# A change to a kernel

A Trainium2 kernel in raw Bass. Each change is traced through the code before it is run; then its result is given, and at the end why.

## The inputs

From the reference program:

~~~python
D_MODEL = 1024
BATCH = 1
SEQ = 512
DEPTH = 2
N_META = 16
D_FF = 2816
NORM_EPS = 1e-6
NEG_INF = -1e30
SWA_Q_HEADS = 8
SWA_KV_HEADS = 2
SWA_HEAD_DIM = 64
SWA_WINDOW = 128
SWA_BLOCK = 128
REL_BUCKETS = 32
REL_MAX_DIST = 128
SWA_Q_DIM = SWA_Q_HEADS * SWA_HEAD_DIM
SWA_KV_DIM = SWA_KV_HEADS * SWA_HEAD_DIM
DN_HEADS = 4
DN_HEAD_DIM = 128
DN_DIM = DN_HEADS * DN_HEAD_DIM
DN_CONV = 4
DN_CHUNK = 64
GLA_HEADS = 4
GLA_KEY_DIM = D_MODEL // 2
GLA_VAL_DIM = D_MODEL
GLA_GATE_RANK = 16
GLA_GATE_NORM = 16.0
GLA_CHUNK = 64
N_EVEN = (DEPTH + 1) // 2
N_ODD = DEPTH // 2
EVEN_IN_SIZES = (SWA_Q_DIM, SWA_KV_DIM, SWA_KV_DIM, DN_DIM, DN_DIM, DN_DIM, DN_DIM, DN_HEADS, DN_HEADS)
EVEN_IN_DIM = sum(EVEN_IN_SIZES)
EVEN_MIX_DIM = SWA_Q_DIM + DN_DIM
ODD_IN_SIZES = (GLA_KEY_DIM, GLA_KEY_DIM, GLA_VAL_DIM, GLA_VAL_DIM, GLA_GATE_RANK)
ODD_IN_DIM = sum(ODD_IN_SIZES)
kernel_name = "hybrid_swa_deltanet_gla_macaron"
_drawn_inputs = setup_inputs
def setup_inputs(seed: int = 0) -> dict:
    key = jax.random.key(seed)
    ks = jax.random.split(key, 24)
    f32 = jnp.float32
    def nrm(k, shape, fan_in):
        return jax.random.normal(k, shape, f32) * fan_in ** -0.5
    dt = jnp.exp(jax.random.uniform(ks[10], (N_EVEN, DN_HEADS), f32) * (math.log(0.1) - math.log(0.001))
                 + math.log(0.001))
    return {
        "x": jax.random.normal(ks[0], (BATCH, SEQ, D_MODEL), f32),
        "meta_tokens": jax.random.normal(ks[1], (N_META, D_MODEL), f32),
        "norm_w": 1.0 + 0.02 * jax.random.normal(ks[2], (DEPTH, 6, D_MODEL), f32),
        "ffn_w_gate": nrm(ks[3], (DEPTH, 2, D_MODEL, D_FF), D_MODEL),
        "ffn_w_up": nrm(ks[4], (DEPTH, 2, D_MODEL, D_FF), D_MODEL),
        "ffn_w_down": nrm(ks[5], (DEPTH, 2, D_FF, D_MODEL), D_FF),
        "rel_bias_table": 0.5 * jax.random.normal(ks[6], (REL_BUCKETS, SWA_Q_HEADS), f32),
        "even_w_in": nrm(ks[7], (N_EVEN, D_MODEL, EVEN_IN_DIM), D_MODEL),
        "even_conv_w": nrm(ks[8], (N_EVEN, DN_CONV, 3 * DN_DIM), DN_CONV),
        "swa_sinks": jax.random.normal(ks[9], (N_EVEN, SWA_Q_HEADS), f32),
        "dn_a_log": jnp.log(jax.random.uniform(ks[11], (N_EVEN, DN_HEADS), f32, 1.0, 16.0)),
        "dn_dt_bias": dt + jnp.log(-jnp.expm1(-dt)),
        "dn_norm_w": 1.0 + 0.02 * jax.random.normal(ks[12], (N_EVEN, DN_HEAD_DIM), f32),
        "even_w_out": nrm(ks[13], (N_EVEN, EVEN_MIX_DIM, D_MODEL), EVEN_MIX_DIM),
        "odd_w_in": nrm(ks[14], (N_ODD, D_MODEL, ODD_IN_DIM), D_MODEL),
        "gla_w_gate_up": nrm(ks[15], (N_ODD, GLA_GATE_RANK, GLA_KEY_DIM), GLA_GATE_RANK),
        "gla_b_gate": 0.1 * jax.random.normal(ks[16], (N_ODD, GLA_KEY_DIM), f32),
        "gla_norm_w": 1.0 + 0.02 * jax.random.normal(ks[17], (N_ODD, GLA_VAL_DIM // GLA_HEADS), f32),
        "odd_w_out": nrm(ks[18], (N_ODD, GLA_VAL_DIM, D_MODEL), GLA_VAL_DIM),
    }
def setup_inputs(seed=0):
    import zlib
    import numpy as np
    out = dict(_drawn_inputs(seed))
    spreads = {}
    factors = {'swa_sinks': 4.274, 'dn_norm_w': 3.105, 'gla_norm_w': 5.699}
    for name, (base, spread) in spreads.items():
        noise = np.random.default_rng([zlib.crc32(name.encode()), seed]).standard_normal(out[name].shape)
        drawn = base * np.exp(spread * noise) if base else spread * noise
        out[name] = __import__('jax').numpy.asarray(drawn.astype(out[name].dtype))
    for name, factor in factors.items():
        out[name] = (out[name] * factor).astype(out[name].dtype)
    return out
~~~

## The kernel

This version passes the check below. Parts that the changes do not touch are left out, as marked.

~~~python
from contextlib import ExitStack
import numpy as np
import concourse.bass as bass
from concourse import mybir
ACT = mybir.ActivationFunctionType
ALU = mybir.AluOpType
AX = mybir.AxisListType
F32 = mybir.dt.float32
F32R = mybir.dt.float32r
P = 128
META = 16
SEQ = 512
TOK = META + SEQ
GATES_OUT = 6
KEYS_FROM = 14
D = 1024
DT = D // P
FF = 2816
FT = FF // P
FH = FT // 2
# ... lines 21 to 24 left out
QH, KVH, HD = 8, 2, 64
GRP = QH // KVH
NBLK = SEQ // P
DH = 4
CONV = 4
GH = 4
CH = 64
RING = 4
# ... lines 33 to 38 stand in the diff
RANK = 16
DN_DIM = 128
CONST_LOADS = 11
SCALAR_LOADS = 6
VEC_ROWS = CONV * 3 * DH + 4 + 2 + 1
HALF = TOK // 2
# ... lines 45 to 48 left out
SELF_N = 2 * META - 1
V_BAND, V_NEAR, V_FAR, V_SELF = 0, BAND_N, BAND_N + META_N, BAND_N + 2 * META_N
V_ALL = V_SELF + SELF_N
# ... lines 52 to 76 left out
        cols = first + np.arange(len(rel))
# ... lines 78 to 92 left out
    def __init__(self, kind, layer, slots, cols, before, ffn=None):
        self.kind, self.layer, self.slots, self.cols, self.ffn = kind, layer, slots, cols, ffn
# ... lines 95 to 99 left out
        self.x0 = before["x"]
        self.a0 = before["a"]
        before["slots"] += slots
        if kind in ("gu", "in"):
# ... lines 104 to 106 left out
        self.split = kind in ("down", "out")
# ... lines 108 to 118 left out
class Norm:
    def __init__(self, layer, post, pre, half, cols, before, pair, sum_pair):
        self.post_col = None if post is None else (6 * layer + post) * DT
        self.pre_col = None if pre is None else (6 * layer + pre) * DT
        self.half, self.cols, self.pair = half, cols, pair
        self.split = post is not None
        self.sum_pair = sum_pair
        self.copy_pair = (pair + RING - 1) % RING
        self.t0 = META if cols == TAIL else 0
        self.f0, self.h0, self.x0 = before["f"], before["h"], before["x"]
# ... lines 129 to 135 left out
    def count(self, phase, before):
        if phase is not None:
            before["f"] += phase.early
            before["sq"] += phase.early
            before["added"] += phase.early if self.split else DT - 1
        if not self.split:
            before["h"] += DT
        if self.pre_col is not None:
            before["x"] += 2 * DT if self.split else DT
            if not self.split:
                before["sq"] += DT
                before["added"] += DT
        if self.split:
            before["h"] += 2 * DT
            before["part"] += 2
            before["late"] += 2 * phase.late
            before["late_added"] += 2 * (phase.late - 1)
            before["made"] += phase.late
class Mix:
    def __init__(self, layer, x0, evac0, slots):
        self.layer, self.x0, self.evac0, self.slots = layer, x0, evac0, slots
# ... lines 157 to 163 left out
        phase = steps[-1][1] if post is not None else None
# ... lines 165 to 172 left out
        cols = FULL
# ... lines 174 to 205 left out
    for at, (kind, step) in enumerate(steps):
# ... lines 207 to 215 left out
class Core:
    def __init__(self, nc, ctx, steps):
        self.nc, self.steps = nc, steps
        self.phases = [s for kind, s in steps if kind == "dense"]
        def sb(name, shape, dt=F32):
            return ctx.enter_context(nc.sbuf_tensor(name, shape, dt))
        def sem(name):
            return ctx.enter_context(nc.semaphore(name))
# ... lines 224 to 230 left out
        self.ident = sb("ident", [P, P])
        self.ones = sb("ones", [P, P])
        self.norm_cols = sb("norm_cols", [P, 12 * DT])
        self.vec_cols = sb("vec_cols", [P, 64])
# ... lines 235 to 238 left out
        self.x_hl = sb("x_hl", [P, 2, DT, TOK], F32R)
        self.arena = (nc.sbuf_base + 31) // 32 * 32
        self.acts = sb("acts", [P, 2, FT, TOK], F32R)
        self.psum = ctx.enter_context(nc.psum_tensor("psum", [P, 8, 512], F32))
        self.f_down = self.at("f_down", [P, DT, TOK], self.x_at)
        self.f_mix = self.at("f_mix", [P, DT, TOK], self.arena)
        at = self.arena
# ... lines 246 to 250 left out
        self.rows_x = rows_at("rows_x", P, NBLK * D)
        self.rows_meta = rows_at("rows_meta", META, D)
        self.rows_norm = rows_at("rows_norm", 12 * DT, P)
        self.rows_vec = rows_at("rows_vec", VEC_ROWS, P)
        self.table = rows_at("table", BUCKETS + 1, QH)
        self.bucket_hot = rows_at("bucket_hot", BUCKETS + 1, V_ALL)
        self.bias_row = rows_at("bias_row", QH, V_ALL)
        self.rows_x = self.rows_x[:].rearrange("p (b d) -> p b d", b=NBLK)
# ... lines 259 to 262 left out
        self.w_lo = sem("w_lo")
        self.slot_used = sem("slot_used")
# ... lines 265 to 273 left out
        self.root_ready = sem("root_ready")
        self.rinv_ready = sem("rinv_ready")
        self.table_set = sem("table_set")
        self.h_new = sem("h_new")
        self.x_hi = sem("x_hi")
        self.x_lo = sem("x_lo")
        self.consts_in = sem("consts_in")
        self.vectors_in = sem("vectors_in")
        self.consts_set = sem("consts_set")
        self.cols_ready = sem("cols_ready")
# ... lines 284 to 289 stand in the diff
        self.h_right = sem("h_right")
        self.weight_in = sem("weight_in")
        self.rows_made = sem("rows_made")
# ... lines 293 to 316 left out
        self.sem = sem
# ... lines 318 to 321 left out
    def at(self, name, shape, offset, dt=F32):
# ... lines 323 to 337 left out
class Slot:
    def __init__(self, phase, i, u, off=0):
        self.i, self.u, self.off = i, u, off
        self.base = phase.slot0 + u + off
        self.local = i * RING + (u + off)
        self.ring = self.base % RING
        self.stage = self.base % 2
        self.pair = self.ring
        self.peeled = isinstance(i, int)
        self.bank = None
        if phase.mix is not None and self.peeled:
            self.pair = shared_pair(phase, self.local)
        self.twice = phase.twice
    def count(self, lag=0):
        return self.i * RING + (self.base + 1 - lag)
    def landed(self):
        first = self.base + RING * (self.i if self.peeled else 1)
        twice = [g for g in self.twice if g <= first and g % 2 == self.stage]
        return self.i * (16 * RING // 2) + 16 * (self.base // 2 + 1 + len(twice))
def walk(core, phase, engine, step, ahead=0, between=None, late=False):
# ... lines 358 to 362 left out
    slots = phase.slots - (RING if late else 0)
# ... lines 364 to 377 left out
def split_hi(core, act, slot, kind):
    act.wait_ge(core.w_landed[slot.stage], slot.landed())
    if not slot.peeled or slot.count() > RING:
        act.wait_ge(core.slot_used, slot.count(RING))
    act.activation(weights(core.w_hl[:, slot.ring, 0, :], *kind), weights(core.stage[:, slot.stage, :], *kind),
                   ACT.Copy).then_inc(core.w_hi, 1)
def split_lo(core, dve, slot, kind):
    dve.wait_ge(core.w_hi, slot.count())
    dve.tensor_tensor(weights(core.w_hl[:, slot.ring, 1, :], *kind), weights(core.stage[:, slot.stage, :], *kind),
                      weights(core.w_hl[:, slot.ring, 0, :].bitcast(F32), *kind), ALU.subtract).then_inc(core.w_lo, 1)
def split_ahead(core, engine, half, phase, i, u):
    slot = Slot(phase, i, u, AHEAD)
    g = phase.slot0 + (i * RING if isinstance(i, int) else RING) + u + AHEAD
    kind = core.slot_kind(g)
# ... lines 392 to 398 stand in the diff
            walk(core, phase, sp, lambda i, u, ph=phase: load_slot(core, sp, a, ph, i, u))
    for b in range(NBLK):
        for half in range(2):
            cols = slice(half * ROW_HALF, (half + 1) * ROW_HALF)
# ... lines 403 to 410 stand in the diff
    if phase.kind == "rows":
        rows = a["ffn_w_down"][phase.layer, phase.ffn][bass.ds(slot.local * P, P), :]
        sp.dma_start(dst[:, 0:D], rows).then_inc(core.w_landed[slot.stage], 16)
        return
    if phase.kind == "gu":
        w = (a["ffn_w_up"] if u % 2 else a["ffn_w_gate"])[phase.layer, phase.ffn]
        col, n, rows = (i * 2 + u // 2) * P, P, w
    elif phase.kind == "down":
        w = a["ffn_w_down"][phase.layer, phase.ffn]
        half = u % 2
        col, n, rows = (i * 2 + u // 2) * P, P, w[half * FH * P:(half + 1) * FH * P]
    else:
        rows = {("in", 0): a["even_w_in"], ("in", 1): a["odd_w_in"],
                ("out", 0): a["even_w_out"], ("out", 1): a["odd_w_out"]}[phase.kind, phase.layer][0]
        col, n = slot.local * P, P
        if slot.peeled:
            col = phase.tile(slot.local) * P
        elif phase.kind == "in":
            col = (slot.local - phase.lead) * P
# ... lines 430 to 432 left out
    dst = weights(dst, tiles, n)
    if phase.kind == "in" and phase.layer == 0 and slot.peeled and slot.local < QH // KVH:
        src = rows[:, 0:QH * HD].rearrange("(k p) (g h d) -> h p k g d", p=P, g=KVH, d=HD)[slot.local]
        dst = dst.rearrange("p k (g d) -> p k g d", g=KVH)
        for g in range(KVH):
            sp.dma_start(dst[:, :, g, :], src[:, :, g, :]).then_inc(core.w_landed[slot.stage], 16)
        return
    src = rows[:, bass.ds(col, n)].rearrange("(k p) n -> p k n", p=P)
    sp.dma_start(dst, src).then_inc(core.w_landed[slot.stage], 16)
def products(core, pe, phase, slot, kt, w_tile, moving, first, last):
    for b, (t0, n) in enumerate(halves(phase.cols)):
        out = core.psum[:, 2 * slot.out_pair + b if slot.bank is None else slot.bank, 0:n]
        for part, moved in ((0, 0), (0, 1), (1, 0)):
            lhs = core.w_hl[:, slot.ring, part, w_tile * P:(w_tile + 1) * P]
            op = pe.matmul(out, lhs, moving[:, moved, kt, t0:t0 + n], start=first and part + moved == 0,
                           stop=last and part == 1)
    return op
def part_products(core, pe, phase, slot, kt, w_tile, moving, part, bank, first, last):
    t0, n = parts(phase.cols)[part]
    at = part * n if phase.cols == TAIL and phase.kind in ("gu", "in") else 0
    out = core.psum[:, bank, at:at + n]
    for side, moved in ((0, 0), (0, 1), (1, 0)):
# ... lines 455 to 478 left out
def part_sums(core, pe, norm, part):
    k, L = core, norm.phase.late
    t0, _ = parts(norm.cols)[part]
    bank = factor_bank(norm, part)
    pe.wait_ge(k.part_added, norm.late_added0 + (part + 1) * (L - 1))
    pe.wait_ge(k.part_sq, norm.late0 + (part + 1) * L)
    for side, buf in enumerate((k.sq_sum, k.t_up)):
        for c in range(norm.blocks):
            first = t0 + c * norm.block
# ... lines 488 to 493 left out
    t0, n = parts(norm.cols)[part]
# ... lines 495 to 500 left out
    t0, n = parts(norm.cols)[part]
    pe.wait_ge(k.part_h_added, (norm.part0 + part + 1) * (DT // 2 - 1))
    sums = square_sums(k, norm, part)
    for side in range(2):
# ... lines 505 to 507 left out
def tensor_late(core, pe, phase):
    k, norm, L = core, phase.after, phase.late
    slots = [Slot(phase, (phase.slots - RING + u) // RING, u) for u in range(RING)]
    moving = k.acts if phase.kind == "down" else k.x_hl
    for part in range(2):
        unit = 0
        for u, slot in enumerate(slots):
            j = u * L // RING
            bank = late_bank(phase, j, part)
# ... lines 517 to 543 left out
def tensor_first(core, pe, phase):
    k, norm = core, phase.before
    L = norm.phase.late
    slots = [Slot(phase, 0, u) for u in range(RING)]
    x0 = phase.x0 - 2 * DT
    def bank(slot, part):
# ... lines 550 to 559 left out
    for kt in range(DT):
        pe.wait_ge(k.x_lo, x0 + kt + 1)
        for slot in slots[0:2]:
# ... lines 563 to 569 left out
    for slot in slots[2:]:
        pe.wait_ge(k.w_lo, slot.count())
        for kt in range(DT):
            one(slot, kt, 0)
    pe.wait_ge(k.pre_root, norm.part0 + 1)
    for kt in range(DT):
        pe.wait_ge(k.x_lo, x0 + DT + kt + 1)
        for slot in slots[0:RING - 1]:
# ... lines 578 to 581 left out
    for kt in range(DT):
        one(slots[RING - 1], kt, 1)
def turned_residual(core, pe, first):
    k = core
    for j, bank in enumerate(ROW_BANKS):
        b, half = first + j // 2, j % 2
        for kt in range(DT // 2):
# ... lines 589 to 593 left out
    for half in range(2):
        for side, part in ((0, 0), (1, 0), (0, 1)):
# ... lines 596 to 601 left out
def tensor_rows(core, pe, phase):
    k = core
    slots = [Slot(phase, s // RING, s % RING) for s in range(FT)]
    pe.wait_ge(k.scaled, phase.evac0 - 2)
    for kt in range(RING):
        pe.wait_ge(k.w_lo, slots[kt].count())
# ... lines 608 to 619 left out
    for kt in range(RING):
        for b in range(2, NBLK):
            op = row_products(k, pe, slots[kt], kt, b)
        op.then_inc(k.slot_used, 1)
    pe.wait_ge(k.act_lo, phase.a0)
    for kt in range(RING, FT - RING):
        pe.wait_ge(k.w_lo, slots[kt].count())
        for b in range(NBLK):
            op = row_products(k, pe, slots[kt], kt, b)
        op.then_inc(k.slot_used, 1)
    for b in range(NBLK):
        for kt in range(FT - RING, FT):
# ... lines 632 to 637 stand in the diff
        tensor_rows(k, pe, phase)
        return
    def weights_ready(slot):
        pe.wait_ge(k.w_lo, slot.count())
    if phase.kind == "down":
        def step(i, u):
            slot = Slot(phase, i, u)
            slot.out_pair = (phase.slot0 + u - u % 2) % RING
            m = i * 2 + u // 2
            weights_ready(slot)
            if u % 2 == 0:
                if isinstance(i, int) and i == 0:
# ... lines 650 to 652 left out
            for kk in range(FH):
                kt = (u % 2) * FH + kk
                if isinstance(i, int) and i == 0 and u < 2:
                    pe.wait_ge(k.act_lo, phase.a0 - FT + kt + 1)
                op = products(k, pe, phase, slot, kt, kk, k.acts, kt == 0, kt == FT - 1)
            op.then_inc(k.slot_used, 1)
        walk(k, phase, pe, step, late=phase.late)
        if phase.late:
            tensor_late(k, pe, phase)
        return
# ... lines 663 to 672 stand in the diff
        slot.bank = OUT_BANKS[slot.local] if turned else None
    if turned:
        pe.wait_ge(k.odd.s_state, GH * STATES)
        pe.wait_ge(k.scaled, phase.evac0)
    for kt in range(DT if group else 0):
        if turned and kt == LAST_TURN_KT:
# ... lines 679 to 691 stand in the diff
        slot.bank = OUT_BANKS[slot.local] if turned else None
# ... lines 693 to 700 stand in the diff
            if phase.mix is not None:
                pe.wait_ge(k.scaled, phase.evac0 + pair_before(phase, slot.local) + 1)
                if phase.layer == 1 and slot.local == GATES_OUT + 2:
                    pe.wait_ge(k.odd.s_gate_x, GH)
            elif phase.kind == "out":
                pe.wait_ge(k.f_out, i * RING + (u + phase.f0 - RING + 1))
# ... lines 707 to 712 stand in the diff
    if phase.late:
# ... lines 714 to 745 stand in the diff
        elif kind == "mix" and step.layer == 0:
            even_tensor(k, pe, step)
        elif kind == "mix":
            odd_tensor(k, pe, step)
def const_rows(k, a):
    loads = [
        (k.ident[:, :], a["masks"][:, C_ID:C_ID + P]),
        (k.rows_norm[0:12 * DT, :], a["norm_w"].rearrange("l n (k p) -> (l n k) p", p=P)),
        (k.rows_vec[0:48, :], a["even_conv_w"][0].rearrange("c (k p) -> (c k) p", p=P)),
        (k.rows_vec[48:52, :], a["gla_b_gate"][0:1, :].rearrange("a (k p) -> (a k) p", p=P)),
        (k.rows_vec[52:54, :], a["gla_norm_w"][0:1, :].rearrange("a (k p) -> (a k) p", p=P)),
        (k.rows_vec[54:55, :], a["dn_norm_w"][0:1, :]),
        (k.table[0:BUCKETS, :], a["rel_bias_table"]),
        (k.bucket_hot[:, :], a["bucket_hot"]),
        (k.heads[:, 0:QH], a["swa_sinks"][0:1, :].broadcast_to([P, QH])),
        (k.heads[:, QH:QH + DH], a["dn_a_log"][0:1, :].broadcast_to([P, DH])),
        (k.heads[:, QH + DH:QH + 2 * DH], a["dn_dt_bias"][0:1, :].broadcast_to([P, DH])),
    ]
    assert len(loads) == CONST_LOADS
    return loads
# ... lines 766 to 769 left out
def root(core, act, norm):
    k = core
    act.wait_ge(k.sum_ready, 1)
    act.activation(token_cols(k.rinv[:, :], norm.cols), bank_cols(k, norm.pair, norm.cols), ACT.Sqrt,
                   bias=k.eps[:, 0:1], scale=1.0 / D).then_inc(k.root_ready, 1)
def load_table(core, act, func):
    core.tables += 1
# ... lines 777 to 782 stand in the diff
        scalar_split(k, act, norm)
        return
    load_table(k, act, ACT.Sqrt)
# ... lines 786 to 794 stand in the diff
        act.activation(buf[:, norm.t0:TOK], tile, ACT.Square).then_inc(k.sq_made, 1)
        if kt == DT // 2:
# ... lines 797 to 802 stand in the diff
    m = phase.early + j
    t0, n = parts(phase.cols)[part]
    src = k.psum[:, late_bank(phase, j, part), 0:n]
    slot = Slot(phase, phase.slots // RING - 1, (j + 1) * RING // L - 1)
    if part:
        act.wait_ge(k.slot_used, slot.count())
# ... lines 809 to 815 left out
    act.activation(squares[:, t0:t0 + n], src, ACT.Square).then_inc(k.part_sq, 1)
    col = norm.post_col + m
    f = k.f_down if phase.kind == "down" else k.f_mix
    act.activation(f[:, m, t0:t0 + n], src, ACT.Copy, scale=k.norm_cols[:, col:col + 1]).then_inc(k.part_out, 1)
def scalar_split(core, act, norm):
    k, phase = core, norm.phase
# ... lines 822 to 824 left out
    for part, (t0, n) in enumerate(parts(norm.cols)):
# ... lines 826 to 831 left out
        act.activation(by_token[:, 0], by_token[:, 1], ACT.Sqrt,
                       bias=k.eps[0:norm.block, 1:2] if norm.half else k.eps[0:norm.block, 0:1],
                       scale=(4.0 if norm.half else 1.0) / D).then_inc(k.part_root, 1)
        for pair in range(DT // 2):
            act.wait_ge(k.h_new, norm.h0 + part * DT + 2 * pair + 2)
            for kt in (2 * pair, 2 * pair + 1):
                col = norm.pre_col + kt
                act.activation(k.x_hl[:, 0, kt, t0:t0 + n], k.h[:, kt, t0:t0 + n], ACT.Copy,
                               scale=k.norm_cols[:, col:col + 1]).then_inc(k.x_hi, 1)
# ... lines 841 to 853 left out
def pre_root(core, act, norm, part):
    k = core
    t0, n = parts(norm.cols)[part]
    act.wait_ge(k.pre_sums, norm.part0 + part + 1)
    act.activation(k.rinv[:, t0:t0 + n], k.psum[:, pre_bank(norm, part), 0:n], ACT.Sqrt, bias=k.eps[:, 0:1],
                   scale=1.0 / D).then_inc(k.pre_root, 1)
# ... lines 860 to 873 left out
        slot = Slot(phase, i, u)
# ... lines 875 to 896 left out
def result_tile(core, act, phase, slot, pair, m, odd, buf):
    k, norm = core, phase.after
    src = bank_cols(k, pair, phase.cols)
    if phase.kind == "out" and phase.layer == 1:
        src = k.psum[:, OUT_BANKS[m], 0:SEQ]
    act.wait_ge(k.slot_used, slot.count())
# ... lines 903 to 905 left out
    act.activation(token_cols(squares[:, :], phase.cols), src, ACT.Square).then_inc(k.sq_made, 1)
    col = norm.post_col + m
    scale = k.norm_cols[:, col:col + 1] if isinstance(m, int) else k.norm_cols[:, bass.ds(col, 1)]
    act.activation(token_cols(tile_at(buf, m), phase.cols), src, ACT.Copy, scale=scale).then_inc(k.f_out, 1)
def scalar_rows(core, act, phase):
# ... lines 911 to 913 left out
    for b in range(NBLK):
        act.wait_ge(k.h_turned, 2 * b + 1)
        act.activation(k.h_rows[:, b, 0:ROW_HALF], k.psum[:, ROW_BANKS[2 * b % 4], :], ACT.Copy).then_inc(k.h_left, 1)
    for s in range(1, FT - AHEAD):
        split_ahead(k, act, split_hi, phase, s // RING, s % RING)
    for b in range(NBLK):
# ... lines 920 to 924 left out
                       accum_out=k.by_token[:, 1, b:b + 1]).then_inc(k.rows_sq, 1)
        act.wait_ge(k.rows_sum, b + 1)
        act.activation(k.by_token[:, 0, b:b + 1], k.by_token[:, 0, b:b + 1], ACT.Sqrt, bias=k.eps[:, 1:2],
# ... lines 928 to 945 stand in the diff
        elif kind == "norm":
            scalar_norm(k, act, step)
        elif step.layer == 0:
            even_scalar(k, act, step)
        else:
            odd_scalar(k, act, step)
def vector_norm(core, dve, norm):
    k, t0 = core, norm.t0
# ... lines 954 to 964 stand in the diff
def vector_split(core, dve, norm):
    k, phase, block = core, norm.phase, norm.block
    f = k.f_down if norm.half else k.f_mix
    last = phase.slots // RING - 1
    for part, (t0, n) in enumerate(parts(norm.cols)):
        q = norm.part0 + part
        bank = factor_bank(norm, part)
        by_token = k.by_token[0:block, :, part * norm.blocks:(part + 1) * norm.blocks]
        dve.wait_ge(k.part_sums, q + 1)
        made = k.psum[0:block, bank, 0:2 * norm.blocks]
# ... lines 975 to 984 left out
        def scale_f(pair):
            tile = f[:, 2 * pair:2 * pair + 2, t0:t0 + n]
            factor = k.psum[:, bank, 0:n].unsqueeze(1).broadcast_to([P, 2, n])
            dve.tensor_tensor(tile, tile, factor, ALU.mult).then_inc(k.part_scaled, 1)
        def add(pair):
            dve.wait_ge(k.part_scaled, q * (DT // 2) + pair + 1)
            h = k.h[:, 2 * pair:2 * pair + 2, t0:t0 + n]
            dve.tensor_tensor(h, h, f[:, 2 * pair:2 * pair + 2, t0:t0 + n], ALU.add).then_inc(k.h_new, 2)
        scale_f(0)
        add(0)
        for pair in range(DT // 2):
# ... lines 996 to 998 left out
            for kt in (2 * pair, 2 * pair + 1):
                dve.wait_ge(k.x_hi, norm.x0 + part * DT + kt + 1)
                col = norm.pre_col + kt
                dve.scalar_tensor_tensor(k.x_hl[:, 1, kt, t0:t0 + n], k.h[:, kt, t0:t0 + n],
                                         k.norm_cols[:, col:col + 1], k.x_hl[:, 0, kt, t0:t0 + n].bitcast(F32),
                                         ALU.mult, ALU.subtract).then_inc(k.x_lo, 1)
# ... lines 1005 to 1014 left out
    for part, (t0, n) in enumerate(parts(norm.cols)):
        dve.wait_ge(k.pre_root, norm.part0 + part + 1)
        dve.reciprocal(k.rinv[:, t0:t0 + n], k.rinv[:, t0:t0 + n]).then_inc(k.pre_inverse, 1)
def vector_dense(core, dve, phase):
# ... lines 1019 to 1022 left out
    def step(i, u):
        slot = Slot(phase, i, u)
        src = bank_cols(k, slot.pair, phase.cols)
        rinv = token_cols(k.rinv[:, :], phase.cols)
        if phase.kind not in ("gu", "in"):
# ... lines 1028 to 1036 left out
        if phase.kind == "in":
# ... lines 1038 to 1041 left out
            if slot.peeled:
                tile = k.proj[phase.layer][0:rows, at, :]
                src = k.psum[0:rows, 2 * slot.pair:2 * slot.pair + 2, 0:HALF]
# ... lines 1045 to 1048 left out
        else:
# ... lines 1050 to 1056 left out
            dve.tensor_tensor(up, up, gate, ALU.mult).then_inc(k.act_full, 1)
# ... lines 1058 to 1068 left out
def vector_rows(core, dve, phase):
    k = core
    split_ahead(k, dve, split_lo, phase, 0, 0)
    for b in range(NBLK):
        dve.wait_ge(k.h_turned, 2 * b + 2)
        dve.tensor_copy(k.h_rows[:, b, ROW_HALF:D], k.psum[:, ROW_BANKS[2 * b % 4 + 1], :]).then_inc(k.h_right, 1)
# ... lines 1075 to 1079 left out
    for b in range(NBLK):
        for half in (1, 0):
            cols = slice(half * ROW_HALF, (half + 1) * ROW_HALF)
            if half:
# ... lines 1084 to 1086 left out
            dve.tensor_tensor(k.rows_out[:, b, cols], k.psum[:, 2 * b + half, :], k.weight_row[:, cols], ALU.mult)\
# ... lines 1088 to 1092 left out
        dve.reciprocal(total, total).then_inc(k.rows_inverse, 1)
        dve.wait_ge(k.rows_inverse, b + 1)
        dve.wait_ge(k.rows_weighted, 2 * b + 2)
        for half in range(2):
# ... lines 1097 to 1102 stand in the diff
    dve.memset(k.eps[:, 0:1], EPS).then_inc(k.consts_set, 1)
# ... lines 1104 to 1118 stand in the diff
        elif kind == "norm":
            vector_norm(k, dve, step)
        elif step.layer == 0:
# ... lines 1122 to 1126 left out
    t0 = META if cols == TAIL else 0
# ... lines 1128 to 1136 left out
    k, phase, L = core, norm.phase, norm.phase.late
    t0, n = parts(norm.cols)[part]
# ... lines 1139 to 1147 left out
    k, phase = core, norm.phase
# ... lines 1149 to 1151 left out
def gpsimd_program(core, pool, a):
    k = core
    for dst, src in const_rows(k, a)[SCALAR_LOADS:]:
        pool.dma_start(dst, src).then_inc(k.consts_in, 16)
    pool.wait_ge(k.cols_ready, 4)
    pool.dma_start(a["bias_scratch"], k.bias_row[0:QH, :]).then_inc(k.bias_stored, 16)
    for kind, step in k.steps:
# ... lines 1159 to 1189 left out
SILU_AT = {11: 0, 15: DH, 20: 2 * DH}
SUMS_AT = {13: 0, 16: DH}
# ... lines 1192 to 1200 left out
FLIP_BANKS = (2, 3, 6, 7)
class Even:
    def __init__(self, core):
        at, a, x = core.at, core.arena, core.x_at
# ... lines 1205 to 1281 left out
        self.w_set = core.sem("e_w_set")
        self.read_made = core.sem("e_read_made")
        self.v_new = core.sem("e_v_new")
# ... lines 1285 to 1293 stand in the diff
        self.gates_set = core.sem("e_gates_set")
        self.x_first = core.sem("e_x_first")
        self.dl_set = core.sem("e_dl_set")
# ... lines 1297 to 1311 left out
    return sum(len(units) for at, units in table.items() if at < s)
# ... lines 1313 to 1320 left out
def even_gpsimd(core, pool, mix, a):
    k, e = core, core.even
    pool.wait_ge(k.slot_used, mix.slots - EVEN_TILES - 1)
    pool.wait_ge(k.bias_stored, 16)
# ... lines 1325 to 1338 left out
def even_tensor_between(core, pe, mix, s):
    k, e = core, core.even
    ps, proj = k.psum, e.proj
    if s == FLIPS_AT:
        pe.wait_ge(k.scaled, mix.evac0 - EVEN_TILES - 1 + FLIPS_AT + 1)
        for c, (t0, n) in enumerate(BLOCKS):
# ... lines 1345 to 1347 left out
        for j in range(BIAS_FLIPS):
            if j >= len(FLIP_BANKS):
                pe.wait_ge(e.bias_set, j - len(FLIP_BANKS) + 1)
            bank = FLIP_BANKS[j % len(FLIP_BANKS)]
# ... lines 1352 to 1362 left out
    if s in SUMS_AT:
        first = SUMS_AT[s]
# ... lines 1365 to 1374 left out
        for c, (t0, n) in enumerate(BLOCKS):
# ... lines 1376 to 1397 left out
    for i in SCORED_AT.get(s, []):
        b, kv = UNITS[i]
        t0, n = BLOCKS[b]
        rows = slice(HD * kv, HD * (kv + 1))
        first, count = keys(b)
# ... lines 1403 to 1433 left out
        for c, (t0, n) in enumerate(BLOCKS):
# ... lines 1435 to 1440 left out
    ps, (t0, n), b = k.psum, BLOCKS[c], c % 2
# ... lines 1442 to 1461 left out
def even_scalar_between(core, act, mix, s):
# ... lines 1463 to 1472 left out
        t0, n = BLOCKS[b]
# ... lines 1474 to 1488 left out
    if t is not None:
# ... lines 1490 to 1492 left out
        col = (CONV - 1) * 3 * DH + t
# ... lines 1494 to 1505 left out
        first = SILU_AT[s]
# ... lines 1507 to 1565 left out
    scale = HD ** -0.5
# ... lines 1567 to 1570 left out
        count = keys(b)[1]
# ... lines 1572 to 1612 left out
        col = (CONV - 1 - back) * 3 * DH + t
# ... lines 1614 to 1666 left out
    ps, g, (t0, n) = k.psum, e.gates, BLOCKS[c]
# ... lines 1668 to 1700 left out
G_B, G_A, G_SQ, G_SK, G_LN, G_LOG, G_MEAN, G_INV, G_CUM, G_BEG, G_KD, G_DL = range(12)
# ... lines 1702 to 1712 left out
    before = [i for i, (_, c) in enumerate(LEVEL_ITEMS[:j]) if c == LEVEL_ITEMS[j][1]]
# ... lines 1714 to 1718 left out
        self.engine, self.sem, self.n = engine, sem, 0
# ... lines 1720 to 1734 left out
    for c, (t0, n) in enumerate(BLOCKS):
# ... lines 1736 to 1744 left out
        at = j + NBLK + 1
# ... lines 1746 to 1765 left out
        before = item_before(j)
# ... lines 1767 to 1785 left out
        before = item_before(j)
# ... lines 1787 to 1801 left out
        t0, n = BLOCKS[c]
# ... lines 1803 to 1811 left out
    for c, (t0, n) in enumerate(BLOCKS):
# ... lines 1813 to 1826 left out
    def turn(c):
        n = BLOCKS[c][1]
        pe.wait_ge(e.o_scaled, c + 1)
        for h in range(DH):
            op = pe.transpose(ps[:, 4 + c % 2, h * P:h * P + n], e.wide2[0:n, c % 2, h * P:(h + 1) * P],
                              k.ident[0:n, 0:n])
        op.then_inc(e.o_turned, 1)
    for c, (t0, n) in enumerate(BLOCKS):
# ... lines 1835 to 1873 left out
        before = item_before(j)
# ... lines 1875 to 1879 left out
    for c, (t0, n) in enumerate(BLOCKS):
# ... lines 1881 to 1900 left out
    for c, (t0, n) in enumerate(BLOCKS):
# ... lines 1902 to 1927 left out
    for c, (t0, n) in enumerate(BLOCKS):
# ... lines 1929 to 1949 left out
    for c, (t0, n) in enumerate(BLOCKS):
# ... lines 1951 to 1974 left out
        t0, n = BLOCKS[c]
# ... lines 1976 to 1980 left out
    for c, (t0, n) in enumerate(BLOCKS):
# ... lines 1982 to 2015 left out
NORM_GATE = 16.0
CHUNKS = [(0, 0, 0, META)] + [(1 + s // 2, CH * (s % 2), META + s * CH, CH) for s in range(SEQ // CH)]
class Odd:
    def __init__(self, core):
        at, a = core.at, core.arena
# ... lines 2021 to 2032 left out
        self.cols = at("gla_cols", [P, 2 * NBLK * GH + GH * len(CHUNKS)], free + 11 * tile + 16384)
# ... lines 2034 to 2069 left out
        t0, n = BLOCKS[c]
# ... lines 2071 to 2091 left out
OUT_BANKS = (0, 1, 6, 7, 2, 3, 4, 5)
# ... lines 2093 to 2107 left out
        for b, (t0, n) in enumerate(halves(FULL)):
# ... lines 2109 to 2112 left out
        t0, n = BLOCKS[c]
# ... lines 2114 to 2143 left out
    at = KV_GROUPS[g].index(n_chunk) * VD
    return k.psum[:, g % 2, at:at + VD]
def block_bank(k, first, c, cols=VD):
# ... lines 2147 to 2159 left out
        t0, n = BLOCKS[c]
# ... lines 2161 to 2218 left out
        cum, scale = o.ex[:, h, :], 1.0 / NORM_GATE
# ... lines 2220 to 2228 left out
        act.activation(u, u, ACT.Exp, scale=scale).then_inc(o.s_grown, 1)
# ... lines 2230 to 2241 left out
        cols = slice(h * VD, (h + 1) * VD)
# ... lines 2243 to 2255 left out
        act.activation(junk, block_bank(k, 2, c), ACT.Square, scale=float(VD) ** -0.5,
                       accum_out=o.means[:, h, c - 1:c]).then_inc(o.s_o_sq, 1)
# ... lines 2258 to 2398 left out
~~~

## The check

Each version is built for the chip and then run in the instruction-level simulator with its race detector on. The run must end, and the outputs must be finite and agree with the reference within bounds. A version can fail by a data race, a semaphore race, a deadlock, NaN or inf, wrong values, a read of memory that it has not written, or a refusal by the build. The simulator fills memory that was never written with NaN and refuses most reads of bytes that still belong to an earlier tile.

## Change 1, to the kernel above

~~~diff
--- before.py
+++ after.py
@@ -33,6 +33,9 @@
 AHEAD = 3
 ROW_HALF = D // 2
 ROW_BANKS = (5, 7, 4, 6)
+INPUT_SIDES = ((0, META + 2 * P, 6), (META + 2 * P, 2 * P, 7))
+INPUT_SLOTS = 2
+INPUT_SPLITS = (0, 3, 5)
 EVEN_TILES = 22
 EVEN_GATES = 2 * DH
 ODD_TILES = 24
@@ -284,6 +287,10 @@
         self.cols_flip = sem("cols_flip")
         self.tok_in = sem("tok_in")
         self.tok_flip = sem("tok_flip")
+        self.norms_in = sem("norms_in")
+        self.tok_right = sem("tok_right")
+        self.in_high = sem("in_high")
+        self.in_copied = sem("in_copied")
         self.bias_stored = sem("bias_stored")
         self.h_turned = sem("h_turned")
         self.h_left = sem("h_left")
@@ -392,7 +399,7 @@
     if kind:
         half(core, engine, slot, kind)
 def sync_program(core, sp, a):
-    sp.dma_start(core.rows_x, a["x"][0].rearrange("(b p) d -> p b d", p=P)).then_inc(core.tok_in, 16)
+    load_tokens(core, sp, a, 0)
     sp.dma_start(core.rows_meta[:, :], a["meta_tokens"]).then_inc(core.tok_in, 16)
     for kind, phase in core.steps:
         if kind == "dense":
@@ -403,8 +410,14 @@
             sp.wait_ge(core.rows_ready, 2 * b + half + 1)
             sp.dma_start(a["out"][0, b * P:(b + 1) * P, cols], core.rows_out[:, b, cols]).then_inc(core.out_stored, 16)
     sp.wait_ge(core.out_stored, 16 * 2 * NBLK)
+def load_tokens(core, sp, a, half):
+    cols = slice(half * D // 2, (half + 1) * D // 2)
+    sp.dma_start(core.rows_x[:, :, cols], a["x"][0].rearrange("(b p) d -> p b d", p=P)[:, :, cols])\
+        .then_inc(core.tok_right if half else core.tok_in, 16)
 def load_slot(core, sp, a, phase, i, u):
     slot = Slot(phase, i, u)
+    if phase is core.phases[0] and slot.peeled and slot.local == 1:
+        load_tokens(core, sp, a, 1)
     if not slot.peeled or slot.count() > 2:
         sp.wait_ge(core.w_lo, slot.count(2))
     dst = core.stage[:, slot.stage, :]
@@ -632,6 +645,54 @@
             if b == 0:
                 pe.wait_ge(k.w_lo, slots[kt].count())
             row_products(k, pe, slots[kt], kt, b)
+def tensor_input(core, pe, phase):
+    k = core
+    slots = [Slot(phase, 0, u) for u in range(INPUT_SLOTS)]
+    def turn(kt):
+        if kt:
+            pe.wait_ge(k.x_hi, kt)
+            pe.wait_ge(k.h_new, kt)
+        if kt == 0:
+            pe.wait_ge(k.tok_in, 32)
+        elif kt == DT // 2:
+            pe.wait_ge(k.tok_right, 16)
+        cols = slice(kt * P, (kt + 1) * P)
+        pe.transpose(k.psum[:, 6, 0:META], k.rows_meta[0:META, cols], k.ident[0:META, 0:META])
+        for b in range(NBLK):
+            at = META + b * P if b < 2 else (b - 2) * P
+            op = pe.transpose(k.psum[:, 6 + b // 2, at:at + P], k.rows_x[:, b, cols], k.ident[:])
+        op.then_inc(k.tok_flip, 1)
+    def run(slot, kt):
+        if kt == 0:
+            pe.wait_ge(k.w_lo, slot.count())
+        pe.wait_ge(k.x_lo, kt + 1)
+        slot.out_pair = slot.pair
+        op = products(k, pe, phase, slot, kt, kt, k.x_hl, kt == 0, kt == DT - 1)
+        if kt == DT - 1:
+            op.then_inc(k.slot_used, 1)
+    turn(0)
+    turn(1)
+    pe.wait_ge(k.cols_ready, 1)
+    for kt in range(2, DT // 2 + 1):
+        turn(kt)
+        run(slots[0], kt - 2)
+    for kt in range(DT // 2 + 1, DT):
+        turn(kt)
+        run(slots[0], kt - 2)
+        run(slots[1], 2 * (kt - DT // 2 - 1))
+        run(slots[1], 2 * (kt - DT // 2 - 1) + 1)
+    pe.wait_ge(k.x_hi, DT)
+    pe.wait_ge(k.h_new, DT)
+    pe.wait_ge(k.consts_set, 5)
+    pe.wait_ge(k.consts_in, 16 * (CONST_LOADS - SCALAR_LOADS))
+    pe.wait_ge(k.vectors_in, 16 * (SCALAR_LOADS - 2))
+    pe.transpose(k.psum[:, 7, 2 * P:2 * P + VEC_ROWS], k.rows_vec[0:VEC_ROWS, :], k.ident[0:VEC_ROWS, 0:VEC_ROWS])
+    pe.matmul(k.psum[0:QH, 6, 0:512], k.table[:], k.bucket_hot[:, 0:512], start=True, stop=True)
+    pe.matmul(k.psum[0:QH, 7, 0:V_ALL - 512], k.table[:], k.bucket_hot[:, 512:V_ALL], start=True,
+              stop=True).then_inc(k.cols_flip, 1)
+    for slot in slots:
+        run(slot, DT - 2)
+        run(slot, DT - 1)
 def tensor_dense(core, pe, phase):
     k = core
     if phase.kind == "rows":
@@ -663,10 +724,14 @@
     if phase.kind == "out" and phase.layer == 0:
         even_banks_read(k, pe)
     turned = phase.kind == "out" and phase.layer == 1
-    whole_first = phase.kind == "out" or not phase.before.split
+    whole_first = phase.kind == "out"
+    begins = phase is k.phases[0]
     group = [Slot(phase, 0, u) for u in range(RING - 1)] if whole_first else []
-    if not whole_first:
+    if begins:
+        tensor_input(k, pe, phase)
+    elif not whole_first:
         tensor_first(k, pe, phase)
+    done = INPUT_SLOTS if begins else RING - 1 if whole_first else RING
     for slot in group:
         weights_ready(slot)
         slot.out_pair = slot.pair
@@ -679,13 +744,11 @@
             head_turned(k, k.odd, pe, GH - 1)
         pe.wait_ge(k.x_lo, phase.x0 - DT + kt + 1)
         for slot in group:
-            if kt == DT - 1 and slot is group[-1] and phase.kind != "out":
-                token_sum(k, pe, phase.before)
             op = products(k, pe, phase, slot, kt, kt, k.x_hl, kt == 0, kt == DT - 1)
             if kt == DT - 1:
                 op.then_inc(k.slot_used, 1)
     def step(i, u):
-        if isinstance(i, int) and i == 0 and (u < RING - 1 or not whole_first):
+        if isinstance(i, int) and i == 0 and u < done:
             return
         slot = Slot(phase, i, u)
         slot.out_pair = slot.pair
@@ -693,8 +756,9 @@
         weights_ready(slot)
         if turned:
             pass
-        elif phase.kind != "out" and isinstance(i, int) and i == 0:
-            pe.wait_ge(k.root_ready, 1)
+        elif begins and isinstance(i, int) and i == 0:
+            if u == RING - 1:
+                pe.wait_ge(k.root_ready, 1)
         elif phase.kind == "out" and slot.local == RING - 1:
             pe.wait_ge(k.even.o_full, NBLK + 1)
         elif not (isinstance(i, int) and i == 0):
@@ -707,6 +771,8 @@
             else:
                 pe.wait_ge(k.scaled, i * RING + (u + phase.evac0 - RING + 1))
         for kt in range(DT):
+            if begins and isinstance(i, int) and i == 0 and u == INPUT_SLOTS and kt == DT - 2:
+                token_sum(k, pe, phase.before)
             op = products(k, pe, phase, slot, kt, kt, k.x_hl, kt == 0, kt == DT - 1)
         op.then_inc(k.slot_used, 1)
     walk(k, phase, pe, step, between=(even_tensor_between, odd_tensor_between), late=phase.late)
@@ -714,32 +780,16 @@
         tensor_late(k, pe, phase)
 def token_sum(core, pe, norm):
     pe.wait_ge(core.sq_added, DT)
+    pe.wait_ge(core.cols_ready, 4)
     for b, (t0, w) in enumerate(halves(norm.cols)):
         op = pe.matmul(core.psum[:, 2 * norm.pair + b, 0:w], core.ones[:], core.sq_sum[:, t0:t0 + w],
                        start=True, stop=True)
     op.then_inc(core.sum_ready, 1)
 def tensor_program(core, pe):
     k = core
-    pe.wait_ge(k.consts_set, 5)
-    pe.wait_ge(k.vectors_in, 16 * SCALAR_LOADS)
-    pe.wait_ge(k.consts_in, 16 * (CONST_LOADS - SCALAR_LOADS))
-    pe.transpose(k.psum[:, 0, 0:12 * DT], k.rows_norm[0:12 * DT, :], k.ident[0:12 * DT, 0:12 * DT])
-    pe.transpose(k.psum[:, 1, 0:VEC_ROWS], k.rows_vec[0:VEC_ROWS, :], k.ident[0:VEC_ROWS, 0:VEC_ROWS])
-    pe.matmul(k.psum[0:QH, 2, 0:512], k.table[:], k.bucket_hot[:, 0:512], start=True, stop=True)
-    pe.matmul(k.psum[0:QH, 3, 0:V_ALL - 512], k.table[:], k.bucket_hot[:, 512:V_ALL], start=True,
-              stop=True).then_inc(k.cols_flip, 1)
-    pe.wait_ge(k.tok_in, 32)
-    for kt in range(DT):
-        pair = (kt + 2) % RING
-        if kt >= 2:
-            pe.wait_ge(k.h_new, max(kt - RING + 1, 1))
-            pe.wait_ge(k.cols_ready, 4)
-        pe.transpose(k.psum[:, 2 * pair, 0:META], k.rows_meta[0:META, kt * P:(kt + 1) * P], k.ident[0:META, 0:META])
-        for b in range(NBLK):
-            at = META + b * P if b < 2 else (b - 2) * P
-            op = pe.transpose(k.psum[:, 2 * pair + b // 2, at:at + P], k.rows_x[:, b, kt * P:(kt + 1) * P], k.ident[:])
-        op.then_inc(k.tok_flip, 1)
-    pe.wait_ge(k.h_new, DT)
+    pe.wait_ge(k.norms_in, 32)
+    pe.transpose(k.psum[:, 0, 0:12 * DT], k.rows_norm[0:12 * DT, :], k.ident[0:12 * DT, 0:12 * DT])\
+      .then_inc(k.cols_flip, 1)
     for kind, step in k.steps:
         if kind == "dense":
             tensor_dense(k, pe, step)
@@ -777,6 +827,27 @@
     if core.tables > 1:
         act.wait_ge(core.table_set, core.tables - 1)
     act.activation(core.eps[0:1, 3:4], core.eps[0:1, 0:1], func).then_inc(core.table_set, 1)
+def scalar_input(core, act):
+    k = core
+    first = k.phases[0]
+    act.wait_ge(k.cols_flip, 1)
+    act.activation(k.norm_cols[:, :], k.psum[:, 0, 0:12 * DT], ACT.Copy).then_inc(k.cols_ready, 1)
+    act.wait_ge(k.cols_ready, 1)
+    for kt in range(DT):
+        col = first.before.pre_col + kt
+        for side, (t0, n, bank) in enumerate(INPUT_SIDES):
+            if side == 0:
+                act.wait_ge(k.tok_flip, kt + 1)
+            else:
+                act.wait_ge(k.in_copied, kt + 1)
+            act.activation(k.x_hl[:, 0, kt, t0:t0 + n], k.psum[:, bank, 0:n], ACT.Copy,
+                           scale=k.norm_cols[:, col:col + 1]).then_inc(k.x_hi if side else k.in_high, 1)
+        if kt in INPUT_SPLITS:
+            split_hi(k, act, Slot(first, 0, INPUT_SPLITS.index(kt)), (DT, P))
+    act.wait_ge(k.cols_flip, 2)
+    act.activation(k.vec_cols[:, 0:VEC_ROWS], k.psum[:, 7, 2 * P:2 * P + VEC_ROWS], ACT.Copy).then_inc(k.cols_ready, 1)
+    act.activation(k.bias_row[0:QH, 0:512], k.psum[0:QH, 6, 0:512], ACT.Copy).then_inc(k.cols_ready, 1)
+    act.activation(k.bias_row[0:QH, 512:V_ALL], k.psum[0:QH, 7, 0:V_ALL - 512], ACT.Copy).then_inc(k.cols_ready, 1)
 def scalar_norm(core, act, norm):
     k = core
     if norm.split:
@@ -786,9 +857,6 @@
     for kt in range(DT):
         act.wait_ge(k.h_new, norm.h0 + kt + 1)
         tile = k.h[:, kt, norm.t0:TOK]
-        col = norm.pre_col + kt
-        act.activation(k.x_hl[:, 0, kt, norm.t0:TOK], tile, ACT.Copy,
-                       scale=k.norm_cols[:, col:col + 1]).then_inc(k.x_hi, 1)
         if kt >= 2:
             act.wait_ge(k.sq_added, kt - 1)
         buf = k.t_up if kt % 2 else k.t_gate
@@ -797,6 +865,7 @@
             split_ahead(k, act, split_hi, norm.next, 0, 0)
     root(k, act, norm)
     load_table(k, act, ACT.Silu)
+    act.wait_ge(k.bias_stored, 16)
 LATE_AT = {"down": {1: 0}, "out": {0: 0, 1: 1, 2: 2}}
 def late_result(core, act, phase, j, part):
     k, norm, L = core, phase.after, phase.late
@@ -928,18 +997,11 @@
                        scale=4.0 / D).then_inc(k.rows_root, 1)
 def scalar_program(core, act, a):
     k = core
-    for dst, src in const_rows(k, a)[0:SCALAR_LOADS]:
+    for dst, src in const_rows(k, a)[0:2]:
+        act.dma_start(dst, src).then_inc(k.norms_in, 16)
+    for dst, src in const_rows(k, a)[2:SCALAR_LOADS]:
         act.dma_start(dst, src).then_inc(k.vectors_in, 16)
-    split_hi(k, act, Slot(k.phases[0], 0, 0), (DT, P))
-    act.wait_ge(k.cols_flip, 1)
-    act.activation(k.norm_cols[:, :], k.psum[:, 0, 0:12 * DT], ACT.Copy).then_inc(k.cols_ready, 1)
-    act.activation(k.vec_cols[:, 0:VEC_ROWS], k.psum[:, 1, 0:VEC_ROWS], ACT.Copy).then_inc(k.cols_ready, 1)
-    act.activation(k.bias_row[0:QH, 0:512], k.psum[0:QH, 2, 0:512], ACT.Copy).then_inc(k.cols_ready, 1)
-    act.activation(k.bias_row[0:QH, 512:V_ALL], k.psum[0:QH, 3, 0:V_ALL - 512], ACT.Copy).then_inc(k.cols_ready, 1)
-    act.wait_ge(k.consts_set, 5)
-    for u in range(1, AHEAD):
-        split_hi(k, act, Slot(k.phases[0], 0, u), (DT, P))
-    act.wait_ge(k.bias_stored, 16)
+    scalar_input(k, act)
     for kind, step in k.steps:
         if kind == "dense":
             scalar_dense(k, act, step)
@@ -954,11 +1016,6 @@
     if norm.split:
         vector_split(k, dve, norm)
         return
-    for kt in range(DT):
-        dve.wait_ge(k.x_hi, norm.x0 + kt + 1)
-        col = norm.pre_col + kt
-        dve.scalar_tensor_tensor(k.x_hl[:, 1, kt, t0:TOK], k.h[:, kt, t0:TOK], k.norm_cols[:, col:col + 1],
-                                 k.x_hl[:, 0, kt, t0:TOK].bitcast(F32), ALU.mult, ALU.subtract).then_inc(k.x_lo, 1)
     split_ahead(k, dve, split_lo, norm.next, 0, 0)
     dve.wait_ge(k.root_ready, 1)
     dve.reciprocal(k.rinv[:, t0:TOK], k.rinv[:, t0:TOK]).then_inc(k.rinv_ready, 1)
@@ -1097,6 +1154,23 @@
             cols = slice(half * ROW_HALF, (half + 1) * ROW_HALF)
             dve.scalar_tensor_tensor(k.rows_out[:, b, cols], k.rows_out[:, b, cols], total, k.h_rows[:, b, cols],
                                      ALU.mult, ALU.add).then_inc(k.rows_ready, 1)
+def vector_input(core, dve):
+    k = core
+    first = k.phases[0]
+    dve.wait_ge(k.cols_ready, 1)
+    for kt in range(DT):
+        col = first.before.pre_col + kt
+        (_, n_a, bank_a), (t_b, n_b, bank_b) = INPUT_SIDES
+        dve.wait_ge(k.tok_flip, kt + 1)
+        dve.tensor_copy(k.h[:, kt, t_b:TOK], k.psum[:, bank_b, 0:n_b]).then_inc(k.in_copied, 1)
+        dve.wait_ge(k.in_high, kt + 1)
+        dve.tensor_copy(k.h[:, kt, 0:n_a], k.psum[:, bank_a, 0:n_a]).then_inc(k.h_new, 1)
+        dve.wait_ge(k.x_hi, kt + 1)
+        dve.wait_ge(k.h_new, kt + 1)
+        dve.scalar_tensor_tensor(k.x_hl[:, 1, kt, :], k.h[:, kt, :], k.norm_cols[:, col:col + 1],
+                                 k.x_hl[:, 0, kt, :].bitcast(F32), ALU.mult, ALU.subtract).then_inc(k.x_lo, 1)
+        if kt in INPUT_SPLITS:
+            split_lo(k, dve, Slot(first, 0, INPUT_SPLITS.index(kt)), (DT, P))
 def vector_program(core, dve):
     k = core
     dve.memset(k.ones[:, :], 1.0).then_inc(k.consts_set, 1)
@@ -1104,15 +1178,7 @@
     dve.memset(k.eps[:, 1:2], 4 * EPS).then_inc(k.consts_set, 1)
     dve.memset(k.eps[:, 2:3], DN_DIM * EPS).then_inc(k.consts_set, 1)
     dve.memset(k.table[BUCKETS:BUCKETS + 1, :], MASKED).then_inc(k.consts_set, 1)
-    split_lo(k, dve, Slot(k.phases[0], 0, 0), (DT, P))
-    for kt in range(DT):
-        pair = (kt + 2) % RING
-        dve.wait_ge(k.tok_flip, kt + 1)
-        dve.tensor_copy(k.h[:, kt, 0:META + 2 * P], k.psum[:, 2 * pair, 0:META + 2 * P])
-        dve.tensor_copy(k.h[:, kt, META + 2 * P:TOK], k.psum[:, 2 * pair + 1, 0:2 * P]).then_inc(k.h_new, 1)
-        if kt == DT // 2:
-            split_lo(k, dve, Slot(k.phases[0], 0, 1), (DT, P))
-    split_lo(k, dve, Slot(k.phases[0], 0, 2), (DT, P))
+    vector_input(k, dve)
     for kind, step in k.steps:
         if kind == "dense":
             vector_dense(k, dve, step)
@@ -1285,9 +1351,7 @@
         self.o_dn_made = core.sem("e_o_dn_made")
         self.state = core.sem("e_state")
         self.state_read = core.sem("e_state_read")
-        self.o_dn_set = core.sem("e_o_dn_set")
         self.o_sq = core.sem("e_o_sq")
-        self.o_sums = core.sem("e_o_sums")
         self.z_silu = core.sem("e_z_silu")
         self.o_full = core.sem("e_o_full")
         self.gates_raw = core.sem("e_gates_raw")
~~~

### Trace

1. The diff, hunk by hunk.
 - Constants: `INPUT_SIDES` (tokens 0 to 271 in bank 6, 272 to 527 in bank 7), `INPUT_SLOTS`, `INPUT_SPLITS`.
 - Semaphores: `norms_in`, `tok_right`, `in_high` and `in_copied` are added.
 - Sync queue: `rows_x` is loaded in two column halves, the second just before weight slot 1.
 - `tensor_input`: turns tokens through banks 6 and 7, multiplies slots 0 and 1 (banks 0 to 3), then makes the vector and bias flips.
 - `tensor_dense`: `begins`, `done`, a changed `root_ready` wait, and `token_sum` moved into slot 2.
 - `token_sum` gains a `cols_ready` wait; the prologue of `tensor_program` shrinks to the norm flip in bank 0.
 - `scalar_input` writes `norm_cols`, `x_hl` high, `vec_cols` and `bias_row`. `scalar_norm` loses its `x_hl` write and gains the `bias_stored` wait.
 - The constant loads split over `norms_in` and `vectors_in`.
 - `vector_norm` loses its low parts; `vector_input` makes `h` and the low parts.
 - `o_dn_set` and `o_sums` are deleted.

2. Load counts. `const_rows(k, a)[0:2]` is `ident` and `rows_norm`: 2 x 16 = 32, met by `wait_ge(k.norms_in, 32)`. The other four scalar loads give 64 = `16 * (SCALAR_LOADS - 2)`. The pool loads give 5 x 16 = 80 on `consts_in`. `tok_in` gets 16 from the left half and 16 from the meta rows, and PE waits for 32. `tok_right` gets one DMA and a wait of 16. Every wait needs the full total, so no partial DMA count can meet one.

3. Are columns read before landing? The left half is columns 0 to 511, which are kt 0 to 3; `kt == DT // 2`, 4, waits for `tok_right`. The right half is issued at local slot 1, before that slot's own wait, which is absent because count is 2. It depends on nothing in PE. Closed.

4. Bank 0. The norm flip fills columns 0 to 95; ACT copies it and raises `cols_ready` to 1. PE waits for that after `turn(1)` and before the first `run`, so slot 0's banks 0 and 1 are free by then.

5. Banks 6 and 7, by hand. kt = 0: PE flips into 6 and 7 and `tok_flip` becomes 1. ACT reads bank 6 and raises `in_high`; DVE meanwhile reads bank 7 and raises `in_copied`. DVE then waits for `in_high` and reads bank 6, raising `h_new`; ACT waits for `in_copied` and reads bank 7, raising `x_hi`. So the two engines never read one bank together, which the Trainium skill's PSUM page says is an error even for two reads. `turn(1)` waits for `x_hi` 1 and `h_new` 1, the last reader of bank 7 and of bank 6. kt = 4 and 7 repeat this with waits of 4 and 7. After the loop PE waits for 8 and 8 before the vector flip.

6. Same-engine DVE dependence. The low part reads all of `h[:, kt, :]`. `wait_ge(k.h_new, kt + 1)` covers tokens 0 to 271. Tokens 272 to 527 were written by the copy raising `in_copied`; ACT waits for that before `x_hi`, and DVE waits for `x_hi`. Both halves are ordered. `x_hl` high is complete likewise: `in_high` from side 0, `x_hi` from side 1. The product waits for `x_lo` kt + 1.

7. Does PE ever wait on itself in a circle? Slot 0 is split at kt 0, slot 1 at kt 3, slot 2 at kt 5. PE order: turns 0, 1; turn 2, run(0,0); turn 3, run(0,1); turn 4, run(0,2); turn 5, run(0,3), run(1,0), run(1,1); turn 6; turn 7, run(0,5), run(1,4), run(1,5). The first slot 1 product needs `w_lo` 2, from kt 3, whose turn is already issued. ACT at kt 5 needs slot 2 landed; that load needs `w_lo` 1, from kt 0. The largest `x_lo` wait before the tail is 6, met by turn 5. The tail runs kt 6 and 7 for both slots, so each does kt 0 to 7 in order, starting at 0. No cycle.

8. Flips in bank 7. `VEC_ROWS` is 48 + 7 = 55, columns 256 to 310. The bias matmul follows from column 0 with `start=True`; the page on PSUM says a start clears bits and not data, so the flipped vectors survive unless `V_ALL - 512` exceeds 256. `BAND_N` and `META_N` are in lines left out; nothing printed shows an overlap. `consts_set` 5 precedes the table read.

9. Next use of banks 6 and 7. `token_sum` writes `2 * norm.pair + b`; the number of `norm.pair` is not printed. If it is pair 3, the banks were last read by the three ACT copies, and `wait_ge(core.cols_ready, 4)` orders them. Slot 3 waits for `root_ready` at `u == RING - 1`, as it did. Slot 2 writes pair 2, banks 4 and 5, which the input never uses, so its missing wait is harmless. Were the pair 2, old slot 2, accumulating there when `token_sum` was issued, would already have clashed; 0 and 1 likewise. That leaves pair 3.

10. Can `token_sum` starve? It needs `sq_added` 8, from squares of ACT's `scalar_norm`. ACT gets there after `cols_flip` 2, issued before slot 2. At kt 4 it splits slot 3: the load needs `w_lo` 2, already given, and count 4 asks for no `slot_used`. The pool waits for `cols_ready` 4, raised by then. DVE splits slot 3 low before `root_ready`. No circle.

11. Removed waits. ACT's `consts_set` wait is gone, yet `load_table` reads `eps`; ACT has waited for `cols_flip` 2, which PE raises after `consts_set` 5. DVE's later use of `vec_cols` comes after `root_ready`, behind `sum_ready` and `cols_ready` 4. `bias_row` lies in the arena under `acts`; ACT waits for `bias_stored` at the end of `scalar_norm`, before the first dense phase. The squares go to `t_up` and `t_gate`, whose placement is left out, though they serve while `acts` is live.

12. Other phases. `whole_first` is now only `out`; `done` is 3 there, 4 after `tensor_first`, 2 at the beginning, so no slot is skipped or done twice. `slot_used` still rises in order 0, 1, 2, 3. `x_hi`, `x_lo` and `h_new` each total 8, matching `Norm.count`.

13. Deleted semaphores. No printed line uses `o_dn_set` or `o_sums`; the rest of the even part is left out. The net change is two more semaphores.

14. Weighing. No printed line yields a fault. The riskiest new access is the reuse of banks 6 and 7 by each turn while two engines read them; `wait_ge(k.x_hi, kt)` with `wait_ge(k.h_new, kt)` closes it. What remains is in unprinted lines: the semaphore names, the pair and `V_ALL`. The forecast is a pass.

Verdict before the run: it passes the check (chance of passing: 83 in 100).

### Result

The version passed the check. It also gave the right result on a Trainium2 chip.

## Why change 1 passed

A near version failed with a semaphore race:

~~~text
SemaphoreRace: PE (I-704) waits for semaphore $123 tok_in >= 32, which can be met by SP (I-109) (incremented it to 16), SP (I-110) (incremented it to 32) and also by SP (I-110) (incremented it to 32), SP (I-112) (incremented it to 48): on hardware the wait may pass after either.
~~~

From that version to this one (the hunks that bear on the fault; 5 others are left out):

~~~diff
--- before.py
+++ after.py
@@ -288,4 +288,6 @@
         self.tok_in = sem("tok_in")
         self.tok_flip = sem("tok_flip")
+        self.norms_in = sem("norms_in")
+        self.tok_right = sem("tok_right")
         self.in_high = sem("in_high")
         self.in_copied = sem("in_copied")
@@ -412,5 +414,5 @@
     cols = slice(half * D // 2, (half + 1) * D // 2)
     sp.dma_start(core.rows_x[:, :, cols], a["x"][0].rearrange("(b p) d -> p b d", p=P)[:, :, cols])\
-        .then_inc(core.tok_in, 16)
+        .then_inc(core.tok_right if half else core.tok_in, 16)
 def load_slot(core, sp, a, phase, i, u):
     slot = Slot(phase, i, u)
@@ -651,6 +653,8 @@
             pe.wait_ge(k.x_hi, kt)
             pe.wait_ge(k.h_new, kt)
-        if kt % (DT // 2) == 0:
-            pe.wait_ge(k.tok_in, 32 if kt == 0 else 48)
+        if kt == 0:
+            pe.wait_ge(k.tok_in, 32)
+        elif kt == DT // 2:
+            pe.wait_ge(k.tok_right, 16)
         cols = slice(kt * P, (kt + 1) * P)
         pe.transpose(k.psum[:, 6, 0:META], k.rows_meta[0:META, cols], k.ident[0:META, 0:META])
@@ -782,7 +788,6 @@
 def tensor_program(core, pe):
     k = core
-    pe.wait_ge(k.vectors_in, 16 * SCALAR_LOADS)
-    pe.transpose(k.psum[:, 0, 0:12 * DT], k.rows_norm[0:12 * DT, :], k.ident[0:12 * DT, 0:12 * DT])
-    pe.transpose(k.psum[:, 1, 0:VEC_ROWS], k.rows_vec[0:VEC_ROWS, :], k.ident[0:VEC_ROWS, 0:VEC_ROWS])\
+    pe.wait_ge(k.norms_in, 32)
+    pe.transpose(k.psum[:, 0, 0:12 * DT], k.rows_norm[0:12 * DT, :], k.ident[0:12 * DT, 0:12 * DT])\
       .then_inc(k.cols_flip, 1)
     for kind, step in k.steps:
@@ -993,5 +998,7 @@
 def scalar_program(core, act, a):
     k = core
-    for dst, src in const_rows(k, a)[0:SCALAR_LOADS]:
+    for dst, src in const_rows(k, a)[0:2]:
+        act.dma_start(dst, src).then_inc(k.norms_in, 16)
+    for dst, src in const_rows(k, a)[2:SCALAR_LOADS]:
         act.dma_start(dst, src).then_inc(k.vectors_in, 16)
     scalar_input(k, act)
~~~

The token load is now two DMAs, and the place where it could most easily have broken is PE's wait for the first of them. In the near version both halves and the meta rows raise `tok_in`. The message gives SP I-109, I-110 and I-112 taking it to 16, 32 and 48, while PE I-704 waits for 32; by the printed order these are likely the left half, the meta rows and the right half. Nothing holds the right half back until PE has passed or until the left half and the meta rows have landed, so 32 can be made up from increments of the wrong DMAs, and PE could turn rows that have not landed.

The line that keeps it right is `.then_inc(core.tok_right if half else core.tok_in, 16)`. `tok_in` then totals 32, so `pe.wait_ge(k.tok_in, 32)` needs both of its DMAs in full, and `pe.wait_ge(k.tok_right, 16)` at `kt == DT // 2` needs the other. The rule comes from the message, and the Trainium skill's DMA page agrees: DMAs sharing a semaphore can fill each other's count, and one queue does not order their completion. `norms_in` splits the constant loads in the same way: the early wait for 32 covers exactly its two DMAs.

The trace in hindsight. The forecast was right. Steps 2 and 3 decided it: "Every wait needs the full total, so no partial DMA count can meet one" is a property the near version lacked. One list is wrong. Step 7's order of PE leaves out what follows turn 6: run(0,4), run(1,2) and run(1,3). With them each slot does kt 0 to 7 in order, as the step goes on to say, and its waits are unchanged. Step 9 holds: in the old code `group` held slots 0 to 2 and `token_sum` came before slot 2's last product, so a pair of 0, 1 or 2 would have fallen on banks those slots were using; "That leaves pair 3" is an inference by elimination about a value not printed. Step 8 left `V_ALL - 512` against 256 open and step 14 left the pair open; the pass settles that neither fails this check. Steps 11 and 13 also rested on left-out lines.

To carry over. When one DMA is split and a consumer waits for only some of the pieces, check that the semaphore it waits on receives no increment from a later piece that is ordered neither after the wait nor after the increments that the wait counts.
